# Stage order on the Scalar and Vector engines in the MLA preparation phase, and prefetch of the next pass's first head in prompt attention

A Trainium2 kernel in raw Bass, reviewed for correctness before it was run.

## The reference

~~~python
import math
import jax, jax.numpy as jnp
from jax import lax
import numpy as np
D_MODEL = 1024
BATCH = 1
SEQ = 2048
DEPTH = 1
DEC_BATCH = 8
DEC_SEQ = 8
PAST_LEN = 4096
PAGE_SIZE = 128
F32 = jnp.float32
EPS = 1e-6
N_BRANCH = 3
LRU_WIDTH = 512
LRU_BLOCKS = 8
LRU_BLOCK = LRU_WIDTH // LRU_BLOCKS
CONV_W = 4
LRU_C = 8.0
RW_HEADS = 8
RW_HD = 64
RW_WIDTH = RW_HEADS * RW_HD
DECAY_LORA = 64
AAA_LORA = 64
GN_EPS = 64e-5
SHIFT_COLS = 3 * RW_WIDTH + DECAY_LORA + AAA_LORA
SHIFT_SPLITS = (RW_WIDTH, 2 * RW_WIDTH, 3 * RW_WIDTH, 3 * RW_WIDTH + DECAY_LORA)
MLA_HEADS = 8
Q_RANK = 256
KV_RANK = 128
NOPE_DIM = 64
ROPE_DIM = 32
V_DIM = 64
QK_DIM = NOPE_DIM + ROPE_DIM
MLA_WIDTH = MLA_HEADS * V_DIM
ROPE_THETA = 10000.0
SCALE = QK_DIM ** -0.5
Q_BLOCK = 128
IN_SIZES = (LRU_WIDTH, LRU_WIDTH,
            SHIFT_COLS, RW_WIDTH,
            Q_RANK, KV_RANK, ROPE_DIM, MLA_WIDTH,
            N_BRANCH * D_MODEL)
IN_COLS = sum(IN_SIZES)
IN_SPLITS = tuple(int(s) for s in np.cumsum(IN_SIZES)[:-1])
kernel_name = 'hybrid_rglru_rwkv7_mla_decoder_step'
def rms_norm(x, g):
    xf = x.astype(F32)
    y = xf * lax.rsqrt(jnp.mean(xf * xf, axis=-1, keepdims=True) + EPS)
    return (y * g).astype(x.dtype)
def rope_tables(pos):
    inv = 1.0 / (ROPE_THETA ** (jnp.arange(0, ROPE_DIM, 2, dtype=F32) / ROPE_DIM))
    ang = pos.astype(F32)[:, None] * inv[None, :]
    return jnp.cos(ang), jnp.sin(ang)
def apply_rope(x, cos, sin):
    x1, x2 = jnp.split(x, 2, axis=-1)
    c = cos[:, None, :]
    s = sin[:, None, :]
    return jnp.concatenate([x1 * c - x2 * s, x1 * s + x2 * c], axis=-1).astype(x.dtype)
def causal_conv(u, buf, w, b):
    T = u.shape[1]
    full = jnp.concatenate([buf.astype(u.dtype), u], axis=1)
    out = b + sum(full[:, k:k + T] * w[k] for k in range(CONV_W))
    return out.astype(u.dtype), full[:, T:]
def rg_lru(xc, h0, w_r, b_r, w_i, b_i, lam):
    B, T, _ = xc.shape
    xb = xc.reshape(B, T, LRU_BLOCKS, LRU_BLOCK)
    r = jax.nn.sigmoid(jnp.einsum('btnc,ncd->btnd', xb, w_r).reshape(B, T, LRU_WIDTH) + b_r)
    i = jax.nn.sigmoid(jnp.einsum('btnc,ncd->btnd', xb, w_i).reshape(B, T, LRU_WIDTH) + b_i)
    log_a = -LRU_C * r.astype(F32) * jax.nn.softplus(-lam.astype(F32))
    a = jnp.exp(log_a)
    u = jnp.sqrt(-jnp.expm1(2.0 * log_a)) * (i * xc).astype(F32)
    def combine(e1, e2):
        a1, b1 = e1
        a2, b2 = e2
        return a1 * a2, a2 * b1 + b2
    a_cum, b_cum = lax.associative_scan(combine, (a, u), axis=1)
    h = a_cum * h0.astype(F32)[:, None, :] + b_cum
    return h.astype(xc.dtype), h[:, -1].astype(h0.dtype)
def rwkv7_mix(s, prev, S0, p):
    B, T, _ = s.shape
    dt = s.dtype
    s_prev = jnp.concatenate([prev[:, None, :].astype(dt), s[:, :-1]], axis=1)
    xs = s + (s_prev - s) * p['rw_mu']
    r, k, v, wd, ad = jnp.split(xs, SHIFT_SPLITS, axis=-1)
    w = -jax.nn.softplus(-(p['rw_w0'] + jnp.tanh(wd) @ p['rw_w2']).astype(F32)) - 0.5
    decay = jnp.exp(-jnp.exp(w))
    a = jax.nn.sigmoid((p['rw_a0'] + ad @ p['rw_a2']).astype(F32))
    def heads(t):
        return t.reshape(B, T, RW_HEADS, RW_HD)
    kf = heads(k.astype(F32))
    kk = kf * p['rw_kk'].reshape(RW_HEADS, RW_HD)
    kk = kk * lax.rsqrt(jnp.sum(kk * kk, axis=-1, keepdims=True) + 1e-12)
    a_h = heads(a)
    kf = kf * (1.0 + (a_h - 1.0) * p['rw_ka'].reshape(RW_HEADS, RW_HD))
    rf = heads(r.astype(F32))
    vf = heads(v.astype(F32))
    def step(S, inp):
        r_t, w_t, k_t, v_t, kk_t, b_t = inp
        sa = jnp.einsum('bhij,bhj->bhi', S, kk_t)
        S = (S * w_t[:, :, None, :] - sa[..., None] * b_t[:, :, None, :]
             + v_t[..., None] * k_t[:, :, None, :])
        return S, jnp.einsum('bhij,bhj->bhi', S, r_t)
    tm = lambda t: jnp.moveaxis(t, 1, 0)
    S_T, o = lax.scan(step, S0.astype(F32),
                      (tm(rf), tm(heads(decay)), tm(kf), tm(vf), tm(kk), tm(kk * a_h)))
    o = jnp.moveaxis(o, 0, 1)
    mean = jnp.mean(o, axis=-1, keepdims=True)
    var = jnp.mean(jnp.square(o - mean), axis=-1, keepdims=True)
    o = ((o - mean) * lax.rsqrt(var + GN_EPS)).reshape(B, T, RW_WIDTH) * p['rw_gn_g'] + p['rw_gn_b']
    bonus = jnp.sum(rf * kf * p['rw_rk'], axis=-1, keepdims=True) * vf
    o = o + bonus.reshape(B, T, RW_WIDTH)
    return o.astype(dt), S_T.astype(S0.dtype)
def mla_queries(c_q, pos, g_qa, w_uq, g_qn):
    q = jnp.einsum('btr,rhd->bthd', rms_norm(c_q, g_qa), w_uq)
    q = rms_norm(q, g_qn)
    cos, sin = rope_tables(pos)
    return jnp.concatenate([q[..., :NOPE_DIM], apply_rope(q[..., NOPE_DIM:], cos, sin)], axis=-1)
def mla_keys(ckv, kpe, cos, sin, w_ukv, g_kn):
    B, T, _ = ckv.shape
    kv = jnp.einsum('btr,rhd->bthd', ckv, w_ukv)
    k = jnp.concatenate([kv[..., :NOPE_DIM],
                         jnp.broadcast_to(kpe[:, :, None, :], (B, T, MLA_HEADS, ROPE_DIM)).astype(kv.dtype)], axis=-1)
    k = rms_norm(k, g_kn)
    k = jnp.concatenate([k[..., :NOPE_DIM], apply_rope(k[..., NOPE_DIM:], cos, sin)], axis=-1)
    return k, kv[..., NOPE_DIM:]
def mla_prompt_attn(q, k, v):
    B, T, H, _ = q.shape
    nb = T // Q_BLOCK
    qb = jnp.moveaxis(q.reshape(B, nb, Q_BLOCK, H, QK_DIM), 1, 0)
    kpos = jnp.arange(T)
    def one_block(args):
        qi, bi = args
        s = jnp.einsum('bqhd,bkhd->bhqk', qi, k).astype(F32) * SCALE
        qpos = bi * Q_BLOCK + jnp.arange(Q_BLOCK)
        s = jnp.where(kpos[None, :] <= qpos[:, None], s, -jnp.inf)
        pr = jax.nn.softmax(s, axis=-1).astype(v.dtype)
        return jnp.einsum('bhqk,bkhd->bqhd', pr, v)
    o = lax.map(one_block, (qb, jnp.arange(nb)))
    return jnp.moveaxis(o, 0, 1).reshape(B, T, H * V_DIM).astype(q.dtype)
def mla_sample_attn(q, ckv_new, kpe_new, pos, pool_ckv, pool_kpe, layer, page_table, w_ukv, g_kn):
    DB, Ts, H, _ = q.shape
    n_pages = page_table.shape[1]
    def update(carry, s, v):
        m, l, acc = carry
        m_new = jnp.maximum(m, jnp.max(s, axis=-1))
        corr = jnp.exp(m - m_new)
        pe = jnp.exp(s - m_new[..., None])
        return (m_new, l * corr + jnp.sum(pe, axis=-1),
                acc * corr[..., None] + jnp.einsum('bhqk,bkhd->bhqd', pe, v.astype(F32)))
    def page_step(carry, pg):
        phys = page_table[:, pg]
        cos, sin = rope_tables(pg * PAGE_SIZE + jnp.arange(PAGE_SIZE))
        k, v = mla_keys(pool_ckv[layer, phys].astype(q.dtype), pool_kpe[layer, phys].astype(q.dtype),
                        cos, sin, w_ukv, g_kn)
        s = jnp.einsum('bqhd,bkhd->bhqk', q, k).astype(F32) * SCALE
        return update(carry, s, v), None
    init = (jnp.full((DB, H, Ts), -jnp.inf, F32), jnp.zeros((DB, H, Ts), F32),
            jnp.zeros((DB, H, Ts, V_DIM), F32))
    carry, _ = lax.scan(page_step, init, jnp.arange(n_pages))
    cos, sin = rope_tables(pos)
    k, v = mla_keys(ckv_new, kpe_new, cos, sin, w_ukv, g_kn)
    s = jnp.einsum('bqhd,bkhd->bhqk', q, k).astype(F32) * SCALE
    causal = jnp.arange(Ts)[None, :] <= jnp.arange(Ts)[:, None]
    s = jnp.where(causal, s, -jnp.inf)
    m, l, acc = update(carry, s, v)
    o = acc / l[..., None]
    return jnp.transpose(o, (0, 2, 1, 3)).reshape(DB, Ts, H * V_DIM).astype(q.dtype)
def mixer_layer(x, pos, lru_h0, conv_buf, rw_S0, rw_prev, p, attend):
    h = rms_norm(x, p['norm_g'])
    z = h @ p['w_in']
    a_x, a_g, b_s, b_g, c_q, c_kv, c_pe, c_g, gate_logits = jnp.split(z, IN_SPLITS, axis=-1)
    a_c, conv_new = causal_conv(a_x, conv_buf, p['conv_w'], p['conv_b'])
    a_y, lru_h = rg_lru(a_c, lru_h0, p['lru_wr'], p['lru_br'], p['lru_wi'], p['lru_bi'], p['lru_lam'])
    o_a = a_y * jax.nn.silu(a_g)
    b_y, rw_S = rwkv7_mix(b_s, rw_prev, rw_S0, p)
    o_b = b_y * jax.nn.silu(b_g)
    ckv = rms_norm(c_kv, p['mla_g_kva'])
    q = mla_queries(c_q, pos, p['mla_g_qa'], p['mla_w_uq'], p['mla_g_qn'])
    o_c = attend(q, ckv, c_pe) * jax.nn.silu(c_g)
    g_a, g_b, g_c = jnp.split(jax.nn.sigmoid(gate_logits), N_BRANCH, axis=-1)
    merged = g_a * (o_a @ p['w_oa']) + g_b * (o_b @ p['w_ob']) + g_c * (o_c @ p['w_oc'])
    y = x + merged @ p['w_out']
    return y, (lru_h, conv_new, rw_S, b_s[:, -1], ckv, c_pe)
def setup_inputs(seed: int = 0) -> dict:
    key = jax.random.key(seed)
    keys = iter(jax.random.split(key, 64))
    def nrm(shape, scale):
        return jax.random.normal(next(keys), shape, F32) * scale
    def gain(shape):
        return 1.0 + nrm(shape, 0.02)
    n_pages = PAST_LEN // PAGE_SIZE
    n_used = DEC_BATCH * n_pages
    n_pool = n_used + n_used // 4
    page_table = jax.random.permutation(next(keys), n_pool)[:n_used].reshape(DEC_BATCH, n_pages).astype(jnp.int32)
    a_pow = jax.random.uniform(next(keys), (DEPTH, LRU_WIDTH), F32, 0.9, 0.999)
    a_base = a_pow ** (1.0 / LRU_C)
    lru_lam = jnp.log(a_base) - jnp.log1p(-a_base)
    return {
        'x_prompt': nrm((BATCH, SEQ, D_MODEL), 1.0),
        'x_sample': nrm((DEC_BATCH, DEC_SEQ, D_MODEL), 1.0),
        'state_lru_h': nrm((DEPTH, DEC_BATCH, LRU_WIDTH), 0.5),
        'state_lru_conv': nrm((DEPTH, DEC_BATCH, CONV_W - 1, LRU_WIDTH), 1.0),
        'state_rwkv_S': nrm((DEPTH, DEC_BATCH, RW_HEADS, RW_HD, RW_HD), 0.3),
        'state_rwkv_shift': nrm((DEPTH, DEC_BATCH, SHIFT_COLS), 1.0),
        'cache_ckv': nrm((DEPTH, n_pool, PAGE_SIZE, KV_RANK), 1.0),
        'cache_kpe': nrm((DEPTH, n_pool, PAGE_SIZE, ROPE_DIM), 1.0),
        'page_table': page_table,
        'norm_g': gain((DEPTH, D_MODEL)),
        'w_in': nrm((DEPTH, D_MODEL, IN_COLS), D_MODEL ** -0.5),
        'conv_w': nrm((DEPTH, CONV_W, LRU_WIDTH), CONV_W ** -0.5),
        'conv_b': nrm((DEPTH, LRU_WIDTH), 0.02),
        'lru_wr': nrm((DEPTH, LRU_BLOCKS, LRU_BLOCK, LRU_BLOCK), LRU_BLOCK ** -0.5),
        'lru_br': nrm((DEPTH, LRU_WIDTH), 0.02),
        'lru_wi': nrm((DEPTH, LRU_BLOCKS, LRU_BLOCK, LRU_BLOCK), LRU_BLOCK ** -0.5),
        'lru_bi': nrm((DEPTH, LRU_WIDTH), 0.02),
        'lru_lam': lru_lam,
        'rw_mu': jax.random.uniform(next(keys), (DEPTH, SHIFT_COLS), F32),
        'rw_w0': jax.random.uniform(next(keys), (DEPTH, RW_WIDTH), F32, -6.0, -1.0),
        'rw_w2': nrm((DEPTH, DECAY_LORA, RW_WIDTH), 0.1 * DECAY_LORA ** -0.5),
        'rw_a0': nrm((DEPTH, RW_WIDTH), 0.1),
        'rw_a2': nrm((DEPTH, AAA_LORA, RW_WIDTH), AAA_LORA ** -0.5),
        'rw_kk': 0.85 + nrm((DEPTH, RW_WIDTH), 0.02),
        'rw_ka': gain((DEPTH, RW_WIDTH)),
        'rw_rk': nrm((DEPTH, RW_HEADS, RW_HD), 0.1),
        'rw_gn_g': gain((DEPTH, RW_WIDTH)),
        'rw_gn_b': nrm((DEPTH, RW_WIDTH), 0.02),
        'mla_g_qa': gain((DEPTH, Q_RANK)),
        'mla_g_kva': gain((DEPTH, KV_RANK)),
        'mla_w_uq': nrm((DEPTH, Q_RANK, MLA_HEADS, QK_DIM), Q_RANK ** -0.5),
        'mla_w_ukv': nrm((DEPTH, KV_RANK, MLA_HEADS, NOPE_DIM + V_DIM), KV_RANK ** -0.5),
        'mla_g_qn': gain((DEPTH, QK_DIM)),
        'mla_g_kn': gain((DEPTH, QK_DIM)),
        'w_oa': nrm((DEPTH, LRU_WIDTH, D_MODEL), LRU_WIDTH ** -0.5),
        'w_ob': nrm((DEPTH, RW_WIDTH, D_MODEL), RW_WIDTH ** -0.5),
        'w_oc': nrm((DEPTH, MLA_WIDTH, D_MODEL), MLA_WIDTH ** -0.5),
        'w_out': nrm((DEPTH, D_MODEL, D_MODEL), D_MODEL ** -0.5),
    }
def reference(x_prompt, x_sample, state_lru_h, state_lru_conv, state_rwkv_S, state_rwkv_shift,
              cache_ckv, cache_kpe, page_table, norm_g, w_in, conv_w, conv_b, lru_wr, lru_br,
              lru_wi, lru_bi, lru_lam, rw_mu, rw_w0, rw_w2, rw_a0, rw_a2, rw_kk, rw_ka, rw_rk,
              rw_gn_g, rw_gn_b, mla_g_qa, mla_g_kva, mla_w_uq, mla_w_ukv, mla_g_qn, mla_g_kn,
              w_oa, w_ob, w_oc, w_out):
    B, T, _ = x_prompt.shape
    DB, Ts, _ = x_sample.shape
    dt = x_prompt.dtype
    pos_p = jnp.arange(T)
    pos_s = PAST_LEN + jnp.arange(Ts)
    cos_p, sin_p = rope_tables(pos_p)
    hp = x_prompt
    hs = x_sample
    st_p_all = []
    st_s_all = []
    for l in range(DEPTH):
        p = {
            'norm_g': norm_g[l], 'w_in': w_in[l], 'conv_w': conv_w[l], 'conv_b': conv_b[l],
            'lru_wr': lru_wr[l], 'lru_br': lru_br[l], 'lru_wi': lru_wi[l], 'lru_bi': lru_bi[l],
            'lru_lam': lru_lam[l], 'rw_mu': rw_mu[l], 'rw_w0': rw_w0[l], 'rw_w2': rw_w2[l],
            'rw_a0': rw_a0[l], 'rw_a2': rw_a2[l], 'rw_kk': rw_kk[l], 'rw_ka': rw_ka[l],
            'rw_rk': rw_rk[l], 'rw_gn_g': rw_gn_g[l], 'rw_gn_b': rw_gn_b[l],
            'mla_g_qa': mla_g_qa[l], 'mla_g_kva': mla_g_kva[l], 'mla_w_uq': mla_w_uq[l],
            'mla_w_ukv': mla_w_ukv[l], 'mla_g_qn': mla_g_qn[l], 'mla_g_kn': mla_g_kn[l],
            'w_oa': w_oa[l], 'w_ob': w_ob[l], 'w_oc': w_oc[l], 'w_out': w_out[l],
        }
        def attend_prompt(q, ckv, kpe):
            k, v = mla_keys(ckv, kpe, cos_p, sin_p, p['mla_w_ukv'], p['mla_g_kn'])
            return mla_prompt_attn(q, k, v)
        def attend_sample(q, ckv, kpe):
            return mla_sample_attn(q, ckv, kpe, pos_s, cache_ckv, cache_kpe, l, page_table,
                                   p['mla_w_ukv'], p['mla_g_kn'])
        hp, st_p = mixer_layer(hp, pos_p,
                               jnp.zeros((B, LRU_WIDTH), dt),
                               jnp.zeros((B, CONV_W - 1, LRU_WIDTH), dt),
                               jnp.zeros((B, RW_HEADS, RW_HD, RW_HD), dt),
                               jnp.zeros((B, SHIFT_COLS), dt),
                               p, attend_prompt)
        hs, st_s = mixer_layer(hs, pos_s, state_lru_h[l], state_lru_conv[l], state_rwkv_S[l],
                               state_rwkv_shift[l], p, attend_sample)
        st_p_all.append(st_p)
        st_s_all.append(st_s)
    def stack(states, i):
        return jnp.stack([s[i] for s in states], axis=0)
    p_lru_h, p_lru_conv, p_rwkv_S = stack(st_p_all, 0), stack(st_p_all, 1), stack(st_p_all, 2)
    p_rwkv_shift, p_ckv, p_kpe = stack(st_p_all, 3), stack(st_p_all, 4), stack(st_p_all, 5)
    s_lru_h, s_lru_conv, s_rwkv_S = stack(st_s_all, 0), stack(st_s_all, 1), stack(st_s_all, 2)
    s_rwkv_shift, s_ckv, s_kpe = stack(st_s_all, 3), stack(st_s_all, 4), stack(st_s_all, 5)
    return (hp, hs, p_lru_h, p_lru_conv, p_rwkv_S, p_rwkv_shift, p_ckv, p_kpe,
            s_lru_h, s_lru_conv, s_rwkv_S, s_rwkv_shift, s_ckv, s_kpe)
_drawn_inputs = setup_inputs
def setup_inputs(seed=0):
    import zlib
    import numpy as np
    out = dict(_drawn_inputs(seed))
    spreads = {}
    factors = {'cache_ckv': 7.386,
     'cache_kpe': 8.0,
     'lru_br': 8.0,
     'lru_bi': 8.0,
     'rw_w2': 8.0,
     'rw_gn_g': 8.0,
     'rw_gn_b': 8.0,
     'mla_g_qa': 8.0,
     'mla_g_kva': 2.89,
     'mla_g_qn': 8.0,
     'mla_g_kn': 8.0}
    for name, (base, spread) in spreads.items():
        noise = np.random.default_rng([zlib.crc32(name.encode()), seed]).standard_normal(out[name].shape)
        drawn = base * np.exp(spread * noise) if base else spread * noise
        out[name] = __import__('jax').numpy.asarray(drawn.astype(out[name].dtype))
    for name, factor in factors.items():
        out[name] = (out[name] * factor).astype(out[name].dtype)
    return out
~~~

## The kernel before

This version passed the check below.

Parts that the change does not touch are left out, as marked.

~~~python
from contextlib import ExitStack
import numpy as np
import concourse.bass as bass
from concourse import mybir
F32 = mybir.dt.float32
BF16 = mybir.dt.bfloat16
ALU = mybir.AluOpType
ACT = mybir.ActivationFunctionType
AX = mybir.AxisListType
ds = bass.ds
P = 128
D = 1024
T = 2048
DB, TS = 8, 8
NS = DB * TS
TT = T + NS
KD = D // P
NB = T // P
W = 512
IN_COLS = 7200
AX0, AG0, BS0, BG0, CQ0, CKV0, CPE0, CG0, GATE0 = 0, 512, 1024, 2688, 3200, 3456, 3584, 3616, 4128
SHIFT = 1664
H, HD = 8, 64
NOPE, ROPE, QK = 64, 32, 96
R2 = ROPE // 2
QR, KVR = 256, 128
EPS = 1e-6
PAST, PAGE = 4096, 128
NPG = PAST // PAGE
SCALE = QK ** -0.5
NEG = -1e30
ZT_TILES = 29
# ... lines 33 to 39 left out
class Phase:
# ... lines 41 to 49 left out
    def sb(self, name, shape, dt=F32):
        return self.ctx.enter_context(self.nc.sbuf_tensor(f"{self.name}_{name}", shape, dt))
    def ps(self, name, shape, dt=F32):
        return self.ctx.enter_context(self.nc.psum_tensor(f"{self.name}_{name}", shape, dt))
    def sem(self, name):
        self.used.append(self.nc.alloc_semaphore(f"{self.name}_{name}"))
# ... lines 56 to 60 left out
def norm_phase(nc, A, hT, ident):
    with Phase(nc, "n") as p:
# ... lines 63 to 81 left out
        with nc.Block() as block:
# ... lines 83 to 92 left out
            def _(act):
                def stats(i, u, n, j):
                    act.wait_ge(x_in[u], j * 16 + 16)
                    nc.scalar.activation(sq[0:n], xin[0:n, u], ACT.Square, accum_out=ss[0:n, u]).then_inc(ss_ready, 1)
# ... lines 97 to 129 left out
CH = 424
TCH = [(c * CH, min(CH, TT - c * CH)) for c in range(5)]
def trunk_phase(nc, A, O, hT, zT, oaT):
    with Phase(nc, "z") as p:
# ... lines 134 to 144 left out
        CWD = 4
# ... lines 146 to 153 left out
        F = lambda n, k=1: Flow(p.sem(n), k)
# ... lines 155 to 175 left out
        with nc.Block() as block:
            @block.sync
            def _(sp):
                for u in range(2):
                    sp.sem_inc(stored[u], 16)
                def load(n, u, col):
                    sp.dma_start(wt[:, u], w_d[:, :, ds(col, P)]).then_inc(w_in[u], 16)
                def store(n, u):
                    for c in range(5):
                        sp.wait_ge(freed[c], n + 2)
                    sp.dma_start(zT[ds(n, 1)].rearrange("a p t -> (a p) t"), st[:, u]).then_inc(stored[u], 16)
                def body(n, u, col):
                    sp.wait_ge(prod[4], n - 1)
# ... lines 189 to 211 left out
                for n in range(25, 29):
                    body(n, n % 2, CG0 + (n - 25) * P)
                store(27, 1)
                store(28, 0)
                sp.wait_ge(stored[0], 16 * 16)
                sp.wait_ge(stored[1], 15 * 16)
                sp.dma_start(O["p_shift"].rearrange("l b (n p) -> (l b n) p", p=P), zT[8:21, :, T], allow_slow_non_contiguous=True).then_inc(shift_out, 16)
                last = zT[8:21, :, T + 1:TT + 1].rearrange("n p (b t) -> n p b t", b=DB)[:, :, :, TS - 1]
                for b in range(DB):
                    sp.dma_start(O["s_shift"][0, b].rearrange("(n p) -> n p", p=P), last[:, :, b], allow_slow_non_contiguous=True).then_inc(shift_out, 16)
# ... lines 222 to 254 left out
            def _(g):
# ... lines 256 to 258 left out
                def lru_load(n):
# ... lines 260 to 264 left out
                    g.wait_ge(*o_r.before(n))
                    zr = lambda k: zT[ds(n + k, 1)].rearrange("q p t -> (q p) t")
                    g.dma_start(xa[:, 3:3 + T], zr(0)[:, 1:T + 1]).then_inc(in_now, 16)
                    g.dma_start(xb[:, :, 3:3 + TS], zr(0)[:, T + 1:TT + 1].rearrange("p (b t) -> p b t", b=DB)).then_inc(in_now, 16)
# ... lines 269 to 289 left out
                g.wait_ge(zero, 1)
                with g.Fori(0, 4) as n:
                    lru_load(n)
                    lru_store(n)
# ... lines 294 to 376 left out
LAST = NB
def skewed(eng, stages):
    most = max(lag for _, lag in stages)
    lo = most + most % 2
# ... lines 381 to 389 left out
    for s in range(lo):
        step(s, s // 2, s % 2)
    with eng.Fori(lo // 2, NB // 2) as j:
        for par in range(2):
            step(j * 2 + par, j, par)
    for s in range(NB, LAST + most + 1):
        step(s, s // 2, s % 2)
CPREP = QR + KVR + ROPE
def prep_phase(nc, A, O, hT, ident, qT, kT, v_d):
    with Phase(nc, "p") as p:
# ... lines 400 to 436 left out
        with nc.Block() as block:
            @block.sync
            def _(sp):
# ... lines 440 to 459 left out
                def values(i, u, n, j):
                    sp.wait_ge(qkv_copied, i + 1)
                    if n == P:
                        sp.dma_start(v_d[ds(i, 1)].rearrange("a p f -> (a p) f"), vb[:, u]).then_inc(v_stored[u], 16)
                def turned(i, u, n, j):
                    sp.wait_ge(tB_a, i * 2 + 3)
                    sp.wait_ge(tB_v, i * 2 + 3)
                    sp.dma_start(qT[:, :, ds(i * P, n)].rearrange("h d t -> d h t"), qkT[:, u, 0:H, 0:n]).then_inc(qk_stored[u], 16)
                    sp.dma_start(kT[:, :, ds(i * P, n)].rearrange("h d t -> d h t"), qkT[:, u, H:2 * H, 0:n]).then_inc(qk_stored[u], 16)
                skewed(sp, [(latents, 0), (values, 1), (turned, 2)])
                for u, n in ((0, 9), (1, 8)):
                    sp.wait_ge(c_stored[u], 32 * (n + 1))
# ... lines 472 to 474 left out
            def _(g):
# ... lines 476 to 479 left out
                def spread(i, u, n, j):
# ... lines 481 to 483 left out
                    g.tensor_copy(qk[0:n, u, H:2 * H, NOPE:QK],
                                  kpe[0:n, u].unsqueeze(1).broadcast_to([n, H, ROPE])).then_inc(kpe_spread, 1)
                skewed(g, [(take, 0), (spread, 1)])
            @block.tensor
            def _(pe):
# ... lines 489 to 511 left out
                    for c in range(2):
                        last = nc.tensor.matmul(kvp[0:n, c], cT[:, 2, 0:n], wukv[:, c * W:(c + 1) * W], start=True, stop=True)
                    last.then_inc(qkv_done, 1)
                def turn(i, u, n, j):
                    pe.wait_ge(qk_ready, i + 1)
                    for r in range(4):
                        pe.wait_ge((tB_a, tB_v)[r % 2], i * 2 + r // 2 + 1)
                        for q in range(4):
                            last = nc.tensor.transpose(tB[0:QK, r % 2, q, 0:n], qk[0:n, u, 4 * r + q], ident[0:n, 0:n])
                        last.then_inc(tB_done, 1)
                skewed(pe, [(latents, 0), (raise_, 1), (turn, 2)])
            def copy_turned(eng, op, r0, sem):
                def body(i, u, n, j):
                    eng.wait_ge(qk_stored[u], j * 32 + 32)
                    for r in (r0, r0 + 2):
                        eng.wait_ge(tB_done, i * 4 + r + 10)
                        op(qkT[:, u, 4 * r:4 * r + 4, 0:n], tB[0:QK, r % 2, :, 0:n]).then_inc(sem, 1)
                return body
            @block.scalar
            def _(act):
                act.sem_inc(tB_a, 1)
                act.wait_ge(eps_set, 1)
                def stats(i, u, n, j):
                    act.wait_ge(z_done, i + 3)
                    nc.scalar.activation(junk[0:n, 0:QR], zq[0:n, 0:QR], ACT.Square, scale=QR ** -0.5, accum_out=ss[0:n, u, 0:1])
                    nc.scalar.activation(junk[0:n, QR:QR + KVR], zq[0:n, QR:QR + KVR], ACT.Square, scale=KVR ** -0.5,
                                         accum_out=ss[0:n, u, 1:2]).then_inc(ss_ready, 1)
                    act.wait_ge(ss_ready, i + 1)
                    nc.scalar.activation(rt[0:n, u], ss[0:n, u], ACT.Sqrt, bias=eps[0:n]).then_inc(rt_ready, 1)
                def raised(i, u, n, j):
                    act.wait_ge(tA_done, i + 1)
                    nc.scalar.activation(cT[:, :, 0:n], tA[:, 0:3, 0:n], ACT.Copy).then_inc(cT_ready, 1)
                    act.wait_ge(qkv_done, i + 1)
                    act.wait_ge(tB_done, i * 4 + 5)
                    act.wait_ge(v_stored[u], j * 16 + 16)
                    nc.scalar.activation(qk[0:n, u, 0:H].rearrange("p (a b) d -> p a (b d)", a=2), qp[0:n, :, 0:384], ACT.Copy)
                    kv4 = kvp[0:n].rearrange("p c (h d) -> p (c h) d", d=2 * HD)
                    nc.scalar.activation(qk[0:n, u, H:2 * H, 0:NOPE], kv4[:, :, 0:NOPE], ACT.Copy)
                    nc.scalar.activation(vb[0:n, u].rearrange("p (h d) -> p h d", h=H), kv4[:, :, NOPE:2 * HD],
                                         ACT.Copy).then_inc(qkv_copied, 1)
                    act.wait_ge(qkv_copied, i + 1)
                    act.wait_ge(kpe_spread, i + 1)
                    if not isinstance(i, int) or i:
                        act.wait_ge(summed, i)
                    nc.scalar.activation(sq[0:n], qk[0:n, u], ACT.Square, scale=QK ** -0.5).then_inc(squared, 1)
                    act.wait_ge(summed, i + 1)
                    nc.scalar.activation(rt2[0:n, u], sq_s[0:n, u], ACT.Sqrt, bias=eps[0:n]).then_inc(rt2_ready, 1)
                copies = copy_turned(act, lambda o, x: nc.scalar.activation(o, x, ACT.Copy), 0, tB_a)
                skewed(act, [(stats, 0), (raised, 1), (copies, 2)])
            @block.vector
            def _(v):
                v.sem_inc(tB_v, 1)
                v.wait_ge(w_in, 16 * 9)
                nc.vector.tensor_scalar(g_qk[:, 0], g_qk[:, 0], SCALE, None, ALU.mult).then_inc(gain_set, 1)
                v.wait_ge(gain_set, 1)
                def normalise(i, u, n, j):
                    v.wait_ge(rt_ready, i + 1)
                    nc.vector.reciprocal(rs[0:n, u], rt[0:n, u]).then_inc(rs_ready, 1)
                    v.wait_ge(rs_ready, i + 1)
                    v.wait_ge(c_stored[u], j * 32 + 32)
                    if not isinstance(i, int) or i >= 2:
                        v.wait_ge(tA_done, i - 1)
                        v.wait_ge(kpe_spread, i - 1)
                    nc.vector.scalar_tensor_tensor(out=cqn[0:n, u], in0=zq[0:n, 0:QR], scalar=rs[0:n, u, 0:1],
                                                   in1=g_qa[0:n], op0=ALU.mult, op1=ALU.mult)
                    nc.vector.scalar_tensor_tensor(out=ckvn[0:n, u], in0=zq[0:n, QR:QR + KVR], scalar=rs[0:n, u, 1:2],
                                                   in1=g_kva[0:n], op0=ALU.mult, op1=ALU.mult)
                    nc.vector.tensor_copy(kpe[0:n, u], zq[0:n, QR + KVR:CPREP]).then_inc(zn_ready, 1)
                def heads(i, u, n, j):
                    v.wait_ge(squared, i + 1)
                    nc.vector.tensor_reduce(sq_s[0:n, u], sq[0:n], AX.X, ALU.add).then_inc(summed, 1)
                    v.wait_ge(rt2_ready, i + 1)
                    nc.vector.reciprocal(rq[0:n, u], rt2[0:n, u]).then_inc(rq_ready, 1)
                    v.wait_ge(rq_ready, i + 1)
                    link = Chain(v, qk_chain, i * 5)
                    x = qk[0:n, u]
                    link(nc.vector.tensor_tensor(x, x, rq[0:n, u].unsqueeze(2).broadcast_to([n, 2 * H, QK]), ALU.mult))
                    x4 = x.rearrange("p (a h) d -> p a h d", a=2)
                    link(nc.vector.tensor_tensor(x4, x4, g_qk[0:n].unsqueeze(2).broadcast_to([n, 2, H, QK]), ALU.mult))
                    xr = qk[0:n, u, :, NOPE:QK]
                    cb = cos2[0:n, ds(i, 1)].broadcast_to([n, 2 * H, ROPE])
                    sb_ = sin2[0:n, ds(i, 1)].broadcast_to([n, 2 * H, ROPE])
                    link(nc.vector.tensor_tensor(rope_c[0:n], xr, cb, ALU.mult))
                    link(nc.vector.tensor_tensor(rope_s[0:n], xr, sb_, ALU.mult))
                    nc.vector.tensor_tensor(qk[0:n, u, :, NOPE:NOPE + R2], rope_c[0:n, :, 0:R2], rope_s[0:n, :, R2:ROPE], ALU.subtract)
                    link(nc.vector.tensor_tensor(qk[0:n, u, :, NOPE + R2:QK], rope_c[0:n, :, R2:ROPE], rope_s[0:n, :, 0:R2], ALU.add))
                    assert link.n == 5
                    v.sem_inc(qk_ready, 1)
                copies = copy_turned(v, nc.vector.tensor_copy, 1, tB_v)
                skewed(v, [(normalise, 0), (heads, 1), (copies, 2)])
def prompt_attention_phase(nc, A, ident, masks, zT, qT, kT, v_d, ocT):
    identb, causal = masks
    steps = [(e, i) for e in range(2) for i in range(NB)]
    chunks = [(n, c) for n, (e, i) in enumerate(steps) for c in range(i // 4 + 1)]
    at = {nc_: x for x, nc_ in enumerate(chunks)}
    NX, NSTEP = len(chunks), len(steps)
    before = {(n, c): max([at[m, c] for m in range(n) if (m, c) in at], default=-1) for n, c in chunks}
    with Phase(nc, "a") as p:
        qh = p.sb("qh", [QK, 2, T])
        kh = p.sb("kh", [QK, 2, T])
        vh = p.sb("vh", [P, 2, NB, HD + 1])
        pr = p.sb("pr", [P, 2, T])
        prT = p.sb("prT", [P, 2, 4, P])
        mx = p.sb("mx", [P, 2, 4])
        nm = p.sb("nm", [P, 2, 1])
        rl = p.sb("rl", [P, 2, 1])
        o_sb = p.sb("o_sb", [P, NB, P])
        cg = p.sb("cg", [P, T])
        th = p.sb("th", [P, T])
        oc = p.sb("oc", [P, T])
        S = p.ps("S", [P, 4, W])
        tb = [p.ps(f"tb{i}", [P, 4, P]) for i in range(2)]
        ob = p.ps("ob", [P, 2, P])
        ot = p.ps("ot", [P, 4, P])
        q_in, k_in, v_in, cg_in = p.sems("q_in"), p.sems("k_in"), p.sems("v_in"), p.sem("cg_in")
        ones_set = p.sem("ones")
        qk_done, chunk_max, maxed, exp_done, turned = (p.sem(n) for n in ("qkd", "cmx", "mxd", "expd", "trn"))
        copied = p.sems("cp")
        pv_done, rl_ready, o_ready, th_ready, cg_ready = (p.sem(n) for n in ("pvd", "rlr", "orr", "thr", "cgr"))
        ot_done, gated, stored = p.sem("otd"), p.sem("gtd"), p.sem("str")
        PASSES = H // 2
        with nc.Block() as block:
            @block.sync
            def _(sp):
                sp.sem_inc(pv_done, 1)
                sp.sem_inc(gated, 1)
                sp.sem_inc(stored, 16)
                with sp.Fori(0, PASSES) as j:
                    for e in range(2):
                        sp.wait_ge(pv_done, j * NX + 1)
                        h = j * 2 + e
                        sp.dma_start(qh[:, e], qT[ds(h, 1), :, 0:T].rearrange("a d t -> (a d) t")).then_inc(q_in[e], 16)
                        sp.dma_start(kh[:, e], kT[ds(h, 1), :, 0:T].rearrange("a d t -> (a d) t")).then_inc(k_in[e], 16)
                        sp.dma_start(vh[:, e, :, 0:HD], v_d[:, :, ds(h * HD, HD)].rearrange("b p d -> p b d")).then_inc(v_in[e], 16)
                        if e == 0:
                            sp.wait_ge(gated, j * 4 + 1)
                            sp.dma_start(cg[:], zT[ds(j + 25, 1), :, 1:T + 1].rearrange("a p t -> (a p) t")).then_inc(cg_in, 16)
                    sp.wait_ge(gated, j * 4 + 5)
                    sp.dma_start(ocT[ds(j, 1), :, 0:T].rearrange("a p t -> (a p) t"), oc[:]).then_inc(stored, 16)
                sp.wait_ge(stored, 16 * (PASSES + 1))
            @block.gpsimd
            def _(g):
                g.memset(vh[:, :, :, HD:HD + 1], 1.0).then_inc(ones_set, 1)
            @block.tensor
            def _(pe):
                pe.sem_inc(exp_done, 1)
                pe.sem_inc(copied[0], 1)
                pe.sem_inc(copied[1], 1)
                pe.sem_inc(o_ready, 1)
                pe.sem_inc(turned, 1)
                pe.wait_ge(ones_set, 1)
                with pe.Fori(0, PASSES) as j:
                    def scores(n):
                        e, i = steps[n]
                        if i == 0:
                            pe.wait_ge(q_in[e], j * 16 + 16)
                            pe.wait_ge(k_in[e], j * 16 + 16)
                        for c in range(i // 4 + 1):
                            pe.wait_ge(exp_done, j * NX + before[n, c] + 2)
                            cols = min(W, (i + 1) * P - c * W)
                            diag = c == i // 4
                            last = nc.tensor.matmul(S[:, c, 0:cols], qh[:, e, i * P:(i + 1) * P], kh[:, e, c * W:c * W + cols],
                                                    start=True, stop=not diag)
                            if diag:
                                last = nc.tensor.matmul(S[:, c, cols - P:cols], identb[:], causal[:], start=False, stop=True)
                            last.then_inc(qk_done, 1)
                    def turn(x):
                        n, c = chunks[x]
                        e, i = steps[n]
                        pe.wait_ge(exp_done, j * NX + x + 2)
                        pe.wait_ge(copied[x % 2], j * (NX // 2) + x // 2 + 1)
                        for q in range(min(4, i + 1 - 4 * c)):
                            last = nc.tensor.transpose(tb[x % 2][:, q], pr[:, n % 2, (4 * c + q) * P:(4 * c + q + 1) * P], ident[:])
                        last.then_inc(turned, 1)
                    def weigh(x):
                        n, c = chunks[x]
                        e, i = steps[n]
                        if x == 0 or x == NX // 2:
                            pe.wait_ge(v_in[e], j * 16 + 16)
                        if c == 0:
                            pe.wait_ge(o_ready, j * NSTEP + n + 1)
                        pe.wait_ge(copied[x % 2], j * (NX // 2) + x // 2 + 2)
                        for q in range(min(4, i + 1 - 4 * c)):
                            kb = 4 * c + q
                            last = nc.tensor.matmul(ob[:, n % 2, 0:HD + 1], prT[:, x % 2, q], vh[:, e, kb],
                                                    start=(kb == 0), stop=(kb == i))
                        last.then_inc(pv_done, 1)
                    def output(r):
                        pe.wait_ge(o_ready, j * NSTEP + NB + 4 * r + 4 + 1)
                        pe.wait_ge(gated, j * 4 + r + 1)
                        for q in range(4):
                            last = nc.tensor.transpose(ot[:, q], o_sb[:, 4 * r + q], ident[:])
                        last.then_inc(ot_done, 1)
                    for n in range(NSTEP + 1):
                        if n < NSTEP:
                            scores(n)
                        if n >= 1:
                            mine = [x for x in range(NX) if chunks[x][0] == n - 1]
                            for k, x in enumerate(mine):
                                turn(x)
# ... lines 712 to 717 left out
            def copy(eng, op, j, x):
                n, c = chunks[x]
                k = min(4, steps[n][1] + 1 - 4 * c)
                eng.wait_ge(turned, j * NX + x + 2)
                eng.wait_ge(pv_done, j * NX + max(x - 2, -1) + 2)
                op(prT[:, x % 2, 0:k], tb[x % 2][:, 0:k]).then_inc(copied[x % 2], 1)
            @block.scalar
            def _(act):
                with act.Fori(0, PASSES) as j:
                    for n in range(NSTEP + 1):
                        ours = [x for x in range(NX) if chunks[x][0] == n - 1] if n else []
                        new = [x for x in range(NX) if chunks[x][0] == n]
                        for k in range(4):
                            if k < len(ours) and ours[k] % 2:
                                copy(act, lambda o, i: nc.scalar.activation(o, i, ACT.Copy), j, ours[k])
                            if k < len(new):
                                x = new[k]
                                e, i = steps[n]
                                if k == 0:
                                    act.wait_ge(maxed, j * NSTEP + n + 1)
                                    act.wait_ge(turned, j * NX + max([y for y in range(NX) if chunks[y][0] <= n - 2], default=-1) + 2)
                                cols = min(W, (i + 1) * P - k * W)
                                nc.scalar.activation(pr[:, n % 2, k * W:k * W + cols], S[:, k, 0:cols], ACT.Exp,
                                                     bias=nm[:, n % 2]).then_inc(exp_done, 1)
                        if n == 4:
                            act.wait_ge(cg_in, j * 16 + 16)
                            nc.scalar.activation(th[:], cg[:], ACT.Tanh, scale=0.5).then_inc(th_ready, 1)
            @block.vector
            def _(v):
                with v.Fori(0, PASSES) as j:
                    def output(r):
                        v.wait_ge(ot_done, j * 4 + r + 1)
# ... lines 750 to 752 left out
                        nc.vector.scalar_tensor_tensor(out=oc[:, r * W:(r + 1) * W], in0=ot[:].rearrange("p a b -> p (a b)"),
                                                       scalar=0.5, in1=cg[:, r * W:(r + 1) * W],
                                                       op0=ALU.mult, op1=ALU.mult).then_inc(gated, 1)
                    for n in range(NSTEP + 1):
                        if n < NSTEP:
# ... lines 758 to 761 left out
                            for c in range(k):
                                cols = min(W, (i + 1) * P - c * W)
                                v.wait_ge(qk_done, j * NX + at[n, c] + 1)
                                nc.vector.reduce_max(mx[:, n % 2, c:c + 1], S[:, c, 0:cols], AX.X).then_inc(chunk_max, 1)
                            v.wait_ge(chunk_max, j * NX + at[n, k - 1] + 1)
                            v.wait_ge(exp_done, j * NX + max([y for y in range(NX) if chunks[y][0] <= n - 2], default=-1) + 2)
                            nc.vector.tensor_reduce(nm[:, n % 2], mx[:, n % 2, 0:k], AX.X, ALU.max, negate=True).then_inc(maxed, 1)
                        if n >= 1:
                            m = n - 1
                            mine = [x for x in range(NX) if chunks[x][0] == m]
                            for x in mine:
                                if x % 2 == 0:
                                    copy(v, nc.vector.tensor_copy, j, x)
                            e, i = steps[m]
                            v.wait_ge(pv_done, j * NX + mine[-1] + 2)
                            nc.vector.reciprocal(rl[:, m % 2], ob[:, m % 2, HD:HD + 1]).then_inc(rl_ready, 1)
                            v.wait_ge(rl_ready, j * NSTEP + m + 1)
                            nc.vector.tensor_scalar(o_sb[:, i, e * HD:(e + 1) * HD], ob[:, m % 2, 0:HD], rl[:, m % 2],
                                                    None, ALU.mult).then_inc(o_ready, 1)
                        if n == 5:
                            v.wait_ge(th_ready, j + 1)
                            nc.vector.scalar_tensor_tensor(out=cg[:], in0=th[:], scalar=1.0, in1=cg[:],
                                                           op0=ALU.add, op1=ALU.mult).then_inc(cg_ready, 1)
                        if n > NB and (n - NB) % 4 == 3 and n - NB > 4:
                            output((n - NB) // 4 - 1)
                    output(3)
NK = NPG + 1
NG = -(-NK // 4)
HQ = H * TS
def sample_attention_phase(nc, A, O, ident, zT, qT, ocT):
    with Phase(nc, "s") as p:
# ... lines 793 to 826 left out
        oS = p.sb("oS", [P, 4, NS])
        cg = p.sb("cg", [P, 4, NS])
        th = p.sb("th", [P, 4, NS])
        kn = [p.ps(f"kn{i}", [P, W]) for i in range(3)]
# ... lines 831 to 839 left out
        pool_chain, soft_chain, ss_total, rt_ready, mx_ready, mxT_done, diag_ready, mb_done = (
            p.sem(n) for n in ("plc", "sfc", "sst", "rtr", "mxr", "mxt", "dgr", "mbd"))
        sub_ready, exp_ready, pv_done, an_ready, anT_done, anT_copied, pair_done, o_copied = (
            p.sem(n) for n in ("sbr", "exr", "pvd", "anr", "atd", "atc", "prd", "occ"))
        m_ready, rl_ready = p.sem("mrd"), p.sem("rlr")
# ... lines 845 to 848 left out
        def steps(eng, step):
            step(0, 0, 0)
            step(1, 1, 0)
            with eng.Fori(1, DB // 2) as j:
                for u in range(2):
                    step(j * 2 + u, u, j)
# ... lines 855 to 857 left out
        PART = 4 * (-(-NG // 3))
        def load(eng, b, dst, pool, new, sem):
            for g in range(NPG):
                page = eng.value_load(pt[0:1, ds(b * NPG + g, 1)], min_val=0, max_val=pool.shape[0] - 1)
# ... lines 862 to 865 left out
        with nc.Block() as block:
            @block.sync
            def _(sp):
                for dst, src in ((wuk[:].rearrange("p (h d) -> p h d", h=H), A["mla_w_ukv"][0, :, :, 0:NOPE]),
                                 (wuv[:].rearrange("p (h d) -> p h d", h=H), A["mla_w_ukv"][0, :, :, NOPE:2 * HD]),
                                 (gk[:], A["mla_g_kn"][0, 0:NOPE].rearrange("(d a) -> d a", a=1)),
                                 (gk_pe[:], A["mla_g_kn"][:, NOPE:QK].partition_broadcast(P)[:, 0]),
                                 (qs[:], qT[:, 0:NOPE, tok].rearrange("h d t -> d h t")),
                                 (cosk[:], A["cos_old"]), (sink[:], A["sin_old"]),
                                 (cg[:], zT[25:29, :, T + 1:TT + 1].rearrange("n p t -> p n t"))):
                    sp.dma_start(dst, src).then_inc(w_in, 16)
                for q in range(4):
                    sp.dma_start(qpe[32 * q:32 * q + 32], qT[:, NOPE:QK, tok].rearrange("h d t -> d h t")).then_inc(w_in, 16)
                sp.dma_start(pt[:], A["page_table"].rearrange("b n -> (b n)").rearrange("(a n) -> a n", a=1)).then_inc(pt_in, 16)
                sp.wait_ge(pt_in, 16)
                sp.wait_ge(const_set, 2)
                def load_latents(b, u):
                    load(sp, b, ck[:, u, :, 0:KVR], ckv_pool, O["s_ckv"], lambda g: ck_in[u][g // PART])
                load_latents(0, 0)
                load_latents(1, 1)
                with sp.Fori(1, DB // 2) as j:
                    for u in range(2):
                        sp.wait_ge(pv_done, j * 2 + u - 1)
                        apart(sp, idle_sp)
                        load_latents(j * 2 + u, u)
# ... lines 891 to 894 left out
            def _(g):
# ... lines 896 to 909 left out
                def load_keys(b, u):
                    load(g, b, kp[:, u], kpe_pool, O["s_kpe"], lambda page: kp_in[u])
                def step(b, u, j):
                    if not has_pages(b):
# ... lines 914 to 932 left out
            def _(pe):
# ... lines 934 to 965 left out
                def soft(b, u, g):
# ... lines 967 to 973 left out
                    if g == 5:
                        pe.wait_ge(exp_ready, b + 1)
                        for page in range(NK):
                            last = nc.tensor.matmul(mi[0:HQ, 0:KVR + 1], sc[:, u, page], ck[:, u, page], start=(page == 0), stop=(page == NK - 1))
                        last.then_inc(pv_done, 1)
                    if g == 7:
                        pe.wait_ge(an_ready, b + 1)
# ... lines 981 to 1000 left out
            def _(act):
                act.wait_ge(w_in, 16 * 12)
                nc.scalar.activation(th[:], cg[:], ACT.Tanh, scale=0.5).then_inc(th_ready, 1)
                act.wait_ge(const_set, 3)
                def copies(b, u, g):
                    r = (u + g) % 2
                    act.wait_ge(t_done, b * NG + g + 1)
# ... lines 1008 to 1036 left out
            def _(v):
# ... lines 1038 to 1060 left out
                def soft(b, u, g):
# ... lines 1062 to 1081 left out
                    if g == 6:
                        v.wait_ge(pv_done, b + 1)
                        nc.vector.reciprocal(rl[:], mi[0:HQ, KVR:KVR + 1]).then_inc(rl_ready, 1)
                        v.wait_ge(rl_ready, b + 1)
# ... lines 1086 to 1094 left out
                def step(s, u, j):
                    for g in range(NG):
                        if has_pages(s):
                            if g == 0 and not (isinstance(s, int) and s < 2):
                                v.wait_ge(pv_done, s - 1)
                            sums(s, u, g)
                        if has_soft(s):
# ... lines 1102 to 1108 left out
                v.wait_ge(o_copied, DB)
                nc.vector.scalar_tensor_tensor(out=cg[:], in0=th[:], scalar=1.0, in1=cg[:], op0=ALU.add, op1=ALU.mult).then_inc(o_copied, 1)
                v.wait_ge(o_copied, DB + 1)
                nc.vector.scalar_tensor_tensor(out=oS[:], in0=oS[:], scalar=0.5, in1=cg[:], op0=ALU.mult, op1=ALU.mult).then_inc(fin_ready, 1)
C = 64
NBK = W // P
NCH = W // C
NPR = 2 * NBK
LEVELS = 6
DECAY = float(np.exp(-0.5))
GN_EPS = 64e-5
(MU_R, MU_K, MU_V, W0H, A0H, KK, KA, KA1, RK, GNG, GNB) = range(11)
def rwkv_lora_phase(nc, A, zT, wa):
    with Phase(nc, "l") as p:
        raw = p.sb("raw", [P, T + 1])
# ... lines 1124 to 1129 left out
        with nc.Block() as block:
            @block.sync
            def _(sp):
                sp.dma_start(raw[:], zT[20, :, 0:T + 1]).then_inc(in_, 16)
                sp.dma_start(rs[:, :, 1:TS + 1], zT[20, :, T + 1:TT + 1].rearrange("p (b t) -> p b t", b=DB)).then_inc(in_, 16)
                sp.dma_start(rs[:, :, 0], A["state_rwkv_shift"][0, :, 12 * P:SHIFT].rearrange("b p -> p b"), allow_slow_non_contiguous=True).then_inc(in_, 16)
                sp.dma_start(mu[:], A["rw_mu"][0, 12 * P:SHIFT].rearrange("(p a) -> p a", a=1), allow_slow_non_contiguous=True).then_inc(in_, 16)
# ... lines 1137 to 1164 left out
def rwkv_phase(nc, A, O, ident, zT, wa, obT):
    with Phase(nc, "r") as p:
# ... lines 1167 to 1181 left out
        AR = p.sb("AR", [P, 2, NBK, 2, P])
        Bn, Kt, vT, bon = (p.sb(n, [P, 2, W]) for n in ("Bn", "Kt", "vT", "bon"))
        wc = p.sb("wc", [P, 2, NCH])
        GM = p.sb("GM", [P, NPR, 4, P])
        lvl_f = GM[:, 0:LEVELS // 2].rearrange("p a b c -> p (a b c)").rearrange("p (l m c) -> p l m c", l=LEVELS, m=2)
        X = p.sb("X", [P, NPR, P])
        Xt = p.sb("Xt", [P, NPR, P])
        Y = p.sb("Y", [P, NPR, P])
        AH = p.sb("AH", [P, NPR, P])
        TM = p.sb("TM", [P, NBK, 3, P])
        GU = p.sb("GU", [P, NBK, 2, 2, HD])
        QT = p.sb("QT", [P, W])
        IP = p.sb("IP", [P, NCH, P])
        St = p.sb("St", [P, 2, P])
        S0 = p.sb("S0", [P, DB, P])
        SIN = p.sb("SIN", [P, DB, P])
# ... lines 1198 to 1210 left out
        F = lambda n, k=1: Flow(p.sem(n), k)
        c_in, prep, s0_in = p.sem("c_in"), p.sem("prep"), p.sem("s0_in")
        raw_in, bg_in = [F("raw0", 128), F("raw1", 128)], F("bg_in", 16)
        NPO = 4
# ... lines 1215 to 1247 left out
        HALF = [slice(0, HD), slice(HD, P)]
        SLOTS = LEVELS
# ... lines 1250 to 1252 left out
        with nc.Block() as block:
            @block.sync
            def _(sp):
# ... lines 1256 to 1284 left out
                def gates_and_states(n, pair, u, j, c):
                    bsrc = zT[ds(pair + 21, 1)].rearrange("q p t -> (q p) t")
                    if c is None:
                        sp.wait_ge(so_free, pair + 5)
                        for e in range(2):
                            sp.dma_start(S0[HALF[e], :, HALF[e]],
                                         A["state_rwkv_S"][0, :, ds(pair * 2 + e, 1)].rearrange("b h i j -> (h i) b j")).then_inc(s0_in, 16)
                    sp.wait_ge(*gated.before(n))
                    if c is not None:
                        sp.dma_start(bg[:], bsrc[:, 1 + c * W:1 + c * W + W]).then_inc(bg_in.sem, 16)
# ... lines 1295 to 1303 left out
            def _(g):
# ... lines 1305 to 1346 left out
                def results(n, pair, u, j, c):
                    g.wait_ge(*gated.now(n))
                    dst = obT[ds(pair, 1)].rearrange("q p t -> (q p) t")
                    if c is None:
# ... lines 1351 to 1539 left out
            def _(act):
# ... lines 1541 to 1580 left out
                def recurrence(slot, n, pair, u, j, c):
# ... lines 1582 to 1609 left out
                    act.wait_ge(*o_pe.now(n))
                    act.wait_ge(*gated.before(n))
                    f(oT[:], ob[:], ACT.Copy).then_inc(o_cp.sem, 1)
                    if c is None or c == 3:
# ... lines 1614 to 1783 left out
def rwkv_wa(nc, A, O, ident, zT, obT):
    with nc.sbuf_tensor("wa", [P, T + W], F32) as wa:
# ... lines 1786 to 1863 left out
def out_phase(nc, A, O, mT):
    with Phase(nc, "y") as p:
# ... lines 1866 to 1876 left out
        with nc.Block() as block:
            @block.sync
            def _(sp):
                sp.dma_start(wo[:], A["w_out"][0].rearrange("(k p) n -> p k n", p=P)).then_inc(wo_in, 16)
                for f in (y_pe, y_v, *stored):
                    f.start(sp)
                def load(i, u, n, j):
                    sp.wait_ge(*y_v.before2(i))
                    sp.dma_start(mb[:, u, :, 0:n], mT[:, :, ds(i * P, n)].rearrange("k p t -> p k t")).then_inc(m_in[u], 16)
                    sp.dma_start(xb[0:n, u], rows(A["x_prompt"], A["x_sample"], i, n)).then_inc(x_in[u], 16)
                def store(i, u, n, j):
                    sp.wait_ge(*y_v.now(i))
                    sp.dma_start(rows(O["y_p"], O["y_s"], i, n), yb[0:n, u]).then_inc(stored[u].sem, 16)
# ... lines 1890 to 1914 left out
def build(nc, A, O, phases=99):
    dram = lambda n, s: nc.dram_tensor(n, s, F32, kind="Internal").ap()
# ... lines 1917 to 1924 left out
    with ExitStack() as ctx:
        hT = ctx.enter_context(nc.sbuf_tensor("hT", [P, KD, TT], F32))
        ident = ctx.enter_context(nc.sbuf_tensor("ident", [P, P], F32))
        identb = ctx.enter_context(nc.sbuf_tensor("identb", [P, P], BF16))
        causal = ctx.enter_context(nc.sbuf_tensor("causal", [P, P], BF16))
        made = ctx.enter_context(nc.semaphore("made"))
# ... lines 1931 to 1958 left out
OUT = {"y_p": (1, T, D), "y_s": (DB, TS, D), "p_lru_h": (1, 1, 512), "p_lru_conv": (1, 1, 3, 512),
# ... lines 1960 to 1983 left out
def kernel(**inputs):
# ... lines 1985 to 1988 left out
    A = {k[3:]: nc.dram_tensor(k, v.shape, mybir.dt.from_np(v.dtype), kind="ExternalInput").ap() for k, v in arrays.items()}
    O = {k: nc.dram_tensor(f"out_{k}", s, F32, kind="ExternalOutput").ap() for k, s in OUT.items()}
# ... lines 1991 to 1994 left out
~~~

## The change

In the preparation phase the square root of the per-head norms becomes its own stage, `norms`. The Scalar engine issues it after the copies of the transposed block, and the Vector engine likewise issues `copies` before `heads`. Neither engine then sits in the squared/summed/root hand-off while finished transposes wait to be drained. In prompt attention the sync queue loads head 0 of the next pass once the first half of the current pass is done, so the load hides behind the second head's work.

~~~diff
--- before.py
+++ after.py
@@ -553,12 +553,13 @@
                     act.wait_ge(kpe_spread, i + 1)
                     if not isinstance(i, int) or i:
                         act.wait_ge(summed, i)
                     nc.scalar.activation(sq[0:n], qk[0:n, u], ACT.Square, scale=QK ** -0.5).then_inc(squared, 1)
+                def norms(i, u, n, j):
                     act.wait_ge(summed, i + 1)
                     nc.scalar.activation(rt2[0:n, u], sq_s[0:n, u], ACT.Sqrt, bias=eps[0:n]).then_inc(rt2_ready, 1)
                 copies = copy_turned(act, lambda o, x: nc.scalar.activation(o, x, ACT.Copy), 0, tB_a)
-                skewed(act, [(stats, 0), (raised, 1), (copies, 2)])
+                skewed(act, [(stats, 0), (raised, 1), (copies, 2), (norms, 1)])
             @block.vector
             def _(v):
                 v.sem_inc(tB_v, 1)
                 v.wait_ge(w_in, 16 * 9)
@@ -597,9 +598,9 @@
                     link(nc.vector.tensor_tensor(qk[0:n, u, :, NOPE + R2:QK], rope_c[0:n, :, R2:ROPE], rope_s[0:n, :, 0:R2], ALU.add))
                     assert link.n == 5
                     v.sem_inc(qk_ready, 1)
                 copies = copy_turned(v, nc.vector.tensor_copy, 1, tB_v)
-                skewed(v, [(normalise, 0), (heads, 1), (copies, 2)])
+                skewed(v, [(normalise, 0), (copies, 2), (heads, 1)])
 def prompt_attention_phase(nc, A, ident, masks, zT, qT, kT, v_d, ocT):
     identb, causal = masks
     steps = [(e, i) for e in range(2) for i in range(NB)]
     chunks = [(n, c) for n, (e, i) in enumerate(steps) for c in range(i // 4 + 1)]
@@ -635,20 +636,29 @@
             def _(sp):
                 sp.sem_inc(pv_done, 1)
                 sp.sem_inc(gated, 1)
                 sp.sem_inc(stored, 16)
-                with sp.Fori(0, PASSES) as j:
-                    for e in range(2):
-                        sp.wait_ge(pv_done, j * NX + 1)
-                        h = j * 2 + e
-                        sp.dma_start(qh[:, e], qT[ds(h, 1), :, 0:T].rearrange("a d t -> (a d) t")).then_inc(q_in[e], 16)
-                        sp.dma_start(kh[:, e], kT[ds(h, 1), :, 0:T].rearrange("a d t -> (a d) t")).then_inc(k_in[e], 16)
-                        sp.dma_start(vh[:, e, :, 0:HD], v_d[:, :, ds(h * HD, HD)].rearrange("b p d -> p b d")).then_inc(v_in[e], 16)
-                        if e == 0:
-                            sp.wait_ge(gated, j * 4 + 1)
-                            sp.dma_start(cg[:], zT[ds(j + 25, 1), :, 1:T + 1].rearrange("a p t -> (a p) t")).then_inc(cg_in, 16)
+                def load(e, j):
+                    h = j * 2 + e
+                    sp.dma_start(qh[:, e], qT[ds(h, 1), :, 0:T].rearrange("a d t -> (a d) t")).then_inc(q_in[e], 16)
+                    sp.dma_start(kh[:, e], kT[ds(h, 1), :, 0:T].rearrange("a d t -> (a d) t")).then_inc(k_in[e], 16)
+                    sp.dma_start(vh[:, e, :, 0:HD], v_d[:, :, ds(h * HD, HD)].rearrange("b p d -> p b d")).then_inc(v_in[e], 16)
+                def second(j):
+                    sp.wait_ge(pv_done, j * NX + 1)
+                    load(1, j)
+                    sp.wait_ge(gated, j * 4 + 1)
+                    sp.dma_start(cg[:], zT[ds(j + 25, 1), :, 1:T + 1].rearrange("a p t -> (a p) t")).then_inc(cg_in, 16)
+                def store(j):
                     sp.wait_ge(gated, j * 4 + 5)
                     sp.dma_start(ocT[ds(j, 1), :, 0:T].rearrange("a p t -> (a p) t"), oc[:]).then_inc(stored, 16)
+                load(0, 0)
+                with sp.Fori(0, PASSES - 1) as j:
+                    second(j)
+                    sp.wait_ge(pv_done, j * NX + NX // 2 + 1)
+                    load(0, j + 1)
+                    store(j)
+                second(PASSES - 1)
+                store(PASSES - 1)
                 sp.wait_ge(stored, 16 * (PASSES + 1))
             @block.gpsimd
             def _(g):
                 g.memset(vh[:, :, :, HD:HD + 1], 1.0).then_inc(ones_set, 1)
~~~

## The check

The check is the build for the chip, then a run in the instruction-level simulator with its race detector on. The run must end, and the outputs must be finite and agree with the reference within bounds. The ways it can end:

A. it passes
B. a data race: two accesses to the same memory (SBUF, PSUM or DRAM) that nothing orders, a PSUM bank conflict among them
C. a semaphore race: a wait that different increments can meet, or an increment or clear that is not ordered with a wait and can change what the wait sees
D. deadlock or hang: instructions wait on each other for ever, whether the build finds the cycle, the simulator stops, or the run times out
E. NaN or inf turns up in an output or on the way
F. wrong values: finite, but they differ from the reference by more than the check allows
G. a read of memory that was never written or still holds another tile's data, or an access out of bounds
H. the build refuses the kernel: no space, an operand or instruction that the hardware rules do not allow, or a check of the builder such as low-precision accumulation
I. the chip stops the program with an error

## The review, before the run

**Prep phase, deadlock (the main risk of reordering).** At step s:
- Scalar runs `stats(s)`, `raised(s-1)`, `copies(s-2)`, `norms(s-1)`.
- Vector runs `normalise(s)`, `copies(s-2)`, `heads(s-1)`.
- PE's stage list gives latents(s), raise_(s-1), `turn(s-2)`.

Both `copies(s-2)` need `turn(s-2)`, which waits for `qk_ready` at s-1. `heads(s-2)` supplies that in Vector's previous step.

Round r=2 of the turn needs Scalar's first copy, and r=3 needs Vector's first copy. Within the turn, each of those depends only on an earlier round. Before its copies Scalar needs only `stats(s)` and `raised(s-1)`. The visible waits there are `z_done` and `ss_ready` in `stats(s)`, and `tA_done`, `qkv_done`, `tB_done` for turn(s-3), `v_stored`, `qkv_copied`, `kpe_spread` and `summed >= s-1` in `raised(s-1)`. None of these comes from `heads(s-1)`.

After that, `heads(s-1)` gets `squared = s`, posts `summed`, `norms(s-1)` posts `rt2_ready`, and the chain runs. No cycle. At the tail, step 17 has raised(16), copies(15), norms(16) against copies(15), heads(16), and step 18 has copies(16) alone.

**Prep buffers.**
- `sq` is single. `raised(i)` still holds `act.wait_ge(summed, i)` before overwriting it.
- `sq_s[u]`: `heads(i)` writes it after `rt2_ready` of i-2 was already awaited.
- `rt2[u]`: `norms(i)` waits for `summed` i+1, which follows Vector's read in `heads(i-2)`.
- `qk[u]`: `raised(i)` waits `tB_done >= 4i+5`. The copies' `i * 4 + r + 10` implies a start value of 9, so 4i+5 means turn(i-2) is complete.
- `qkT[u]`: still guarded by `qk_stored[u]` at `j * 32 + 32`.
- `tB`: Scalar drains half 0 and Vector half 1, one 2 KiB bank each. PE waits on `(tB_a, tB_v)[r % 2]` before rewriting. No new bank pairing arises.
- `qk_ready` still follows the last `link`. `link` receives an already issued instruction, so its wait must come after that instruction.

**Prompt attention, prefetch into live buffers.** Each head has 4·(1+2+3+4) = 40 chunks, so NX = 80, and chunks 0..39 are exactly e=0. `pv_done` starts at 1. The wait `j * NX + NX // 2 + 1` is met only when chunk 39 of pass j has been weighed.

That weigh is the last read of `vh[:, 0]`. It depends on `scores(15)`, the last read of `qh[:, 0]` and `kh[:, 0]`, and PE completes matmuls in program order. `load(0, j + 1)` therefore cannot overwrite data still to be read. Head 1's reads are at disjoint addresses. The ones column at HD is outside the DMA's `0:HD`.

**Counts.** `q_in[0]`, `k_in[0]` and `v_in[0]` get one load up front and three in the loop: 64, matching `j * 16 + 16` at j=3. Index 1 gets three in the loop plus `second(3)`: 64. `cg_in` gets four. `stored` reaches 16 + 64 = 80, which equals `16 * (PASSES + 1)`. A second load on one semaphore is never issued while the first is in flight, because PE consumed the first before `pv_done` rose.

**cg and oc.** `second(j)` loads `cg` only after `gated >= 4j+1`, so all outputs of pass j-1 are done. The load comes before the half-pass wait, so Scalar's `cg_in` wait at n=4 cannot block the progress SP needs. `store(j)` waits for `4j+5`, as before. SP blocking there cannot stall PE in pass j: both heads and `cg` are already loaded.

**First load.** `load(0, 0)` has no wait. The old one waited for `pv_done >= 1`, which SP itself had posted, so no ordering is lost. Its concurrency with the ones memset is unchanged and the bytes are disjoint.

**Indices and numerics.** The prefetched `h = (j + 1) * 2` reaches at most 6. `zT` blocks remain 25..28. Arithmetic is unchanged, so a NaN or a value drift has no source here.

**Least trusted place.** The Vector order `copies` before `heads` deserves the least trust, because the waits of gpsimd `take` and of PE's latents are not shown. A wait there on something from `heads(s-1)` would close a cycle. Everything those stages feed lies upstream of `heads`, so this is unlikely.

Chances: A 90%, B 3%, C 1%, D 3%, E 0.5%, F 1%, G 0.5%, H 0.7%, I 0.3%.

Forecast: A

## The result

The version passed the check.

## Which parts matter

Each of these was run through the same check:

- the change without its part at lines 560 to 560 (from `skewed(act, [(stats, 0), (raised, 1), (copies, 2)])`) of the kernel before: deadlocked ("DeadlockException: Deadlock detected! / simulate(): machine quiescent with 13 timeline(s) still parked — deadlock: /   core 0 I-21802: parked on SemWait { wait: SyncWait { sync_type: semaphore, id: 110, ant_name: Some("p_zn"), wait_mode: sem_ge_reg, wait_value: None, wait_reg: Some("SP_tmp_1805") }, receive_overhead_ns: 0 }")
- the change without its part at lines 639 to 651 (from `with sp.Fori(0, PASSES) as j:`) of the kernel before: passed the check

## Why

**What the runs decide.** The whole change passed, and it also passed with the old `with sp.Fori(0, PASSES) as j:` loop in prompt attention. The prefetch is therefore not needed for a pass, and this check found no harm in it.

The run that kept the old stage list at line 560 deadlocked. In that version `norms` is defined, but no list calls it. By count, Vector runs `normalise(0)` at step 0, and `normalise(1)` then `heads(0)` at step 1. `heads(0)` reaches `v.wait_ge(rt2_ready, i + 1)` and stops, because the only visible post to `rt2_ready` sits in `norms`. Vector never reaches `normalise(2)`, so `zn_ready` stops at two posts.

The tool's SP line, parked on `p_zn` with a register value, fits SP waiting for a third block inside the `Fori`. The SP wait is among the lines left out, so that link is inferred. This run shows a missing post and says nothing about stage order.

**Stage order in the prep phase.** At step s, Scalar issues raised(s-1), copies(s-2), norms(s-1), and Vector issues copies(s-2), heads(s-1).
- PE's `turn(s-2)` waits for `qk_ready`, which Vector's `heads(s-2)` posted one step earlier.
- Rounds 2 and 3 of a turn wait for the first copy by Scalar and by Vector respectively, through `pe.wait_ge((tB_a, tB_v)[r % 2], i * 2 + r // 2 + 1)`. Neither engine has put a wait on `heads(s-1)` ahead of its copies.
- `squared` is posted in `raised`, ahead of Scalar's copies; after the copies, `summed` and `rt2_ready` follow in order.

The dangerous slip is to move only Vector. Suppose Vector copies first while Scalar still takes the root inside `raised`:
1. Vector sits in `copies(s-2)`, ahead of `heads(s-1)`, waiting for round 3.
2. PE sits in round 2, ahead of round 3, waiting for Scalar's first copy.
3. Scalar sits at the root, ahead of its copies, waiting for `summed` from `heads(s-1)`.

That is a cycle (not run). The opposite half, Scalar moved and Vector left alone, closes no visible cycle: Scalar's copies need only rounds 0 to 2 (not run).

**Buffers in the prep phase.** `sq` has one slot, and `act.wait_ge(summed, i)` stayed in `raised` ahead of the next Square. `sq_s[u]` and `rt2[u]` come back two blocks later, after the `rt2_ready` and `summed` hand-offs have ordered their earlier readers.

**Prefetch in attention.** Each head has 4·(1+2+3+4) = 40 chunks, so NX = 80. `pv_done` starts at 1, and `sp.wait_ge(pv_done, j * NX + NX // 2 + 1)` is met when chunk 39 of pass j has been weighed. That is the last read of `vh[:, 0]`, and it follows the last reads of `qh[:, 0]` and `kh[:, 0]`. Without the final `+ 1`, the load could land while chunk 39 still reads `vh[:, 0]` (not run).

The loop stops at `PASSES - 1`, so `load(0, j + 1)` reaches head 6 at most. A full-length loop would have asked for head 8 of 8 (not run). Each of the six q, k and v semaphores still gets four loads, which matches `j * 16 + 16`. `second(j)` loads head 1 and `cg` before SP waits for the half-pass mark, so PE and Scalar can reach that mark.

**Not settled.** The Vector reorder was not dropped alone. Part of the body of `skewed` and several waits of gpsimd, PE and SP are left out. No run measured speed.

## On a chip

Nothing shown times either reorder, so whether the engines idle less on a chip is open. The PSUM page of the Trainium skill says that two engines on one bank and quadrant at once raise `PSUM_COLLISION`. The indexing of `tB` and its waits keep the engines on separate halves. The declaration of `tB` is left out, so that each half is its own bank is inferred, and only the simulator has exercised this.

## The review in hindsight

The forecast was right. The deciding step set the three stage lists side by side and concluded that both `copies(s-2)` need `heads(s-2)` from the step before and not `heads(s-1)`. Of Scalar's visible waits ahead of its copies it says: "None of these comes from `heads(s-1)`." The prefetch was closed with numbers as well: 40 chunks per head, a `pv_done` start of 1, and 64 increments on each load semaphore.

It picked "The Vector order `copies` before `heads`" as least trusted, but for hidden waits on gpsimd and PE. The visible code held a sharper reason: that order is safe only because Scalar's root moved behind its copies. The review checked the pair together and did not say that the Vector edit depends on the Scalar edit. This is a gap in the explanation and not an error in the verdict.

## What to carry to other kernels

When a stage of a software pipeline is split in two, check that the stage list of the engine that owns it calls the new half: the run with `norms` defined but not listed deadlocked, and the line the tool printed was, by the inference above, a wait two engines away from the missing post. When stages are reordered, write out one step of every engine in issue order and follow each wait from post to post across the engines, to see that the chain ends in a previous step and does not come back to itself. For a prefetch into a live buffer, count the chunks up to its last read, including the semaphore's starting value, and shorten the loop by the trip loaded ahead.
